# A change to a kernel

A Trainium2 kernel in raw Bass. Each change is traced through the code before it is run; then its result is given, and at the end why.

## The inputs

From the reference program:

~~~python
D_MODEL = 1024
BATCH = 1
SEQ = 256
DEPTH = 1
D_RNN = 1024
RNN_BLOCKS = 8
RNN_BW = D_RNN // RNN_BLOCKS
CONV_W = 4
LRU_C = 8.0
N_HEADS = 8
HEAD_DIM = 128
D_ATTN = N_HEADS * HEAD_DIM
MOBA_BLOCK = 256
MOBA_TOPK = 3
Q_CHUNK = 32
N_BRANCH = 2
D_FF = 2816
FFN_CONV_W = 3
D_IN = 2 * D_RNN + 3 * D_ATTN + N_BRANCH * D_MODEL
EPS = 1e-6
NEG = -1e30
ROPE_THETA = 10000.0
BLOCK = 128
HEAD_DIM_2 = 64
SWA_HEADS = 8
SWA_KV_HEADS = 2
SWA_GROUP = SWA_HEADS // SWA_KV_HEADS
WINDOW = 128
MLA_HEADS = 8
MLA_NOPE_DIM = 64
MLA_ROPE_DIM = 32
MLA_V_DIM = 64
MLA_QK_DIM = MLA_NOPE_DIM + MLA_ROPE_DIM
Q_LORA_RANK = 384
KV_LORA_RANK = 256
D_FF_2 = -(-8 * D_MODEL // (3 * 256)) * 256
IN_SIZES = [
    SWA_HEADS * HEAD_DIM_2,
    SWA_KV_HEADS * HEAD_DIM_2,
    SWA_KV_HEADS * HEAD_DIM_2,
    Q_LORA_RANK,
    KV_LORA_RANK,
    MLA_ROPE_DIM,
    D_MODEL,
    D_MODEL,
]
IN_WIDTH = int(sum(IN_SIZES))
IN_OFFSETS = [int(v) for v in np.cumsum(IN_SIZES)[:-1]]
def setup_inputs(seed=0):
    out = dict(first_inputs(seed))
    for name, value in second_inputs(seed + 1).items():
        if name != "x":
            out[name + "_2"] = value
    return out
def setup_inputs(seed=0):
    import zlib
    import numpy as np
    out = dict(_drawn_inputs(seed))
    spreads = {}
    factors = {'norm1_g': 6.286,
     'conv_b': 3.466,
     'b_r': 8.0,
     'b_i': 8.0,
     'q_norm_g': 8.0,
     'k_norm_g': 8.0,
     'norm2_g': 3.353,
     'ffn_conv_b': 8.0,
     'mix_norm_g_2': 8.0,
     'swa_sinks_2': 165.083,
     'q_norm_g_2': 8.0,
     'kv_norm_g_2': 8.0,
     'ffn_norm_g_2': 13.455,
     'final_norm_g_2': 23.969}
    for name, (base, spread) in spreads.items():
        noise = np.random.default_rng([zlib.crc32(name.encode()), seed]).standard_normal(out[name].shape)
        drawn = base * np.exp(spread * noise) if base else spread * noise
        out[name] = __import__('jax').numpy.asarray(drawn.astype(out[name].dtype))
    for name, factor in factors.items():
        out[name] = (out[name] * factor).astype(out[name].dtype)
    return out
~~~

## The kernel

This version passes the check below. Parts that the changes do not touch are left out, as marked.

~~~python
import numpy as np
import concourse.bass as bass
from concourse import mybir
from contextlib import ExitStack
P = 128
SEQ = 256
HALVES = SEQ // P
D = 1024
KD = D // P
FF = 2816
FT = FF // P
HEADS = 8
SLAB = 2048
WIDE = SLAB // KD
RING = 3
# ... lines 16 to 53 left out
S_XR, S_G, S_RI, S_Q, S_K, S_V, S_GATE, S_PR, S_PA, S_OUT = 0, 4, 8, 9, 13, 17, 21, 29, 33, 37
S_RNN = S_Q + 1
S2_SEQ, S2_GA, S2_UQ, S2_UKV, S2_GB = FFN1 + 33, FFN1 + 39, FFN1 + 43, FFN1 + 45, FFN1 + 46
S2_OSWA, S2_OMLA, S2_OUT = FFN1 + 50, FFN1 + 52, FFN1 + 54
FIRST_PIECES = ((0, 1), (1, 2), (2, 3), (3, 4), (4, 6), (6, 8))
FIRST_PIECE_OF = (0, 1, 2, 3, 4, 4, 5, 5)
HEAD, CHUNK = 192, SEQ + 2 * WIDE
# ... lines 61 to 114 left out
    banks, last, before = [], {}, []
# ... lines 116 to 150 left out
PAIR_N = {2: 0, 3: 1, 4: 2, 9: 4, 10: 5, 11: 6, 12: 7}
# ... lines 152 to 160 left out
def pair(p):
    return HEADS + p + 1
def program(nc, t):
    f32, f32r = mybir.dt.float32, mybir.dt.float32r
    ALU, ACT, AX = mybir.AluOpType, mybir.ActivationFunctionType, mybir.AxisListType.X
    with ExitStack() as ctx:
# ... lines 167 to 170 left out
        raw = [sb(f"raw{i}", [P, SLAB]) for i in range(RING)]
        whi = [sb(f"whi{i}", [P, SLAB], f32r) for i in range(RING)]
        wlo = [sb(f"wlo{i}", [P, SLAB], f32r) for i in range(RING)]
# ... lines 174 to 177 left out
        pairs = [(ACT0[:, :, 0:SEQ], ACT0[:, :, SEQ:2 * SEQ]),
                 (sb("ahi1", [P, KD, SEQ], f32r), sb("alo1", [P, KD, SEQ], f32r)),
                 (ACT2[:, :, 0:SEQ], ACT2[:, :, SEQ:2 * SEQ])]
        XA = sb("xa", [P, SLAB])
        GG = sb("gg", [P, SLAB])
        VV = sb("vv", [P, SLAB])
        QK = sb("qk", [P, 2 * SLAB])
# ... lines 185 to 229 left out
        q_s = QK[:, 0:SLAB].rearrange("p (h d) -> p h d", h=HALVES)
        k_s = QK[:, SLAB:2 * SLAB].rearrange("p (h d) -> p h d", h=HALVES)
# ... lines 232 to 250 left out
        act_parts = [tuple(a[:, 2 * i:2 * i + 2, :] for a in pairs[1]) for i in range(2)]
        fing = XA[:, 0:D]
        outp = GG[:, :].rearrange("p (h d) -> p h d", h=HALVES)
        pp = [ctx.enter_context(nc.psum_tensor(f"pp{i}", [P, 2, 512], f32)) for i in range(4)]
        ps = [pp[i // 2][:, i % 2, :] for i in range(8)]
        UP, GATE = pp[3], pp[0]
        def strip_banks(strip):
            return (ps[6], ps[7]) if strip % 2 == 0 else (ps[4], ps[5])
        PST, PSS, PSPT, PSPV, PSA, PSB = ps[2], (ps[3], ps[7]), (ps[4], ps[6]), ps[5], ps[6], ps[7]
        PSM = (ps[6], ps[7], ps[4], ps[5])
# ... lines 261 to 265 left out
        def bank_halves(g):
            return ps[BANK[g]][:, :].rearrange("p (m n) -> p m n", m=2)
        def merged_bank(i):
            return PSM[i % 4][:, :].rearrange("p (m n) -> p m n", m=2)
        def merged_tiles(i):
            return slice(2 * (i % 4), 2 * (i % 4) + 2)
        PSS2 = pp[3]
        PSKR, PSQR = ps[2][0:ROPE, SEQ:2 * SEQ], ps[3]
# ... lines 274 to 279 stand in the diff
        def sums_bank(n):
            return PSA if n == 0 else ps[3]
        first_in = [sem(f"first_in{i}") for i in range(len(FIRST_PIECES) + 2)]
        in_misc, in_fing, out_done = sem("in_misc"), sem("in_fing"), sem("out_done")
        raw_in = [sem(f"raw_in{i}") for i in range(RING)]
        hi_ready, lo_ready, down_used = sem("hi_ready"), sem("lo_ready"), sem("down_used")
        group_done = sem("group_done")
# ... lines 287 to 302 left out
        aT, aTe, aS, aM, aE, aN, aPT, aPTe, aPV, aH, aL = (sem(n) for n in (
# ... lines 304 to 322 left out
        def used_value(s):
            if s == S_XR:
# ... lines 325 to 338 left out
        def x_value(n, c):
# ... lines 340 to 343 left out
            return bank_free["dve"], emptied(GROUP_OF[((S_OUT if n == 1 else S2_OUT) + c // 2, 0)])[1]
        def raw_value(s):
            return 16 * (s // RING)
        @block.sync
        def _(sp_eng):
            e = sp_eng
            def load(s):
                if s >= RING + 2:
                    e.wait_ge(lo_ready, s - RING + 1)
                n = slab_columns(s)
                e.dma_start(raw[s % RING][:, 0:n], t["slabs"][s][:, 0:n]).then_inc(raw_in[s % RING], 16)
            def load_at(s, slot):
                e.wait_ge(lo_ready, s - RING + 1)
                e.dma_start(raw[slot][:, :], t["slabs"][bass.ds(s, 1)].rearrange("o p n -> p (o n)")).then_inc(
                    raw_in[slot], 16)
            def ffn(base, then=None):
# ... lines 360 to 363 left out
                with e.Fori(1, STEPS) as j:
                    for i in range(3):
                        load_at(j * 3 + (base - 1 + i), (base + 2 + i) % RING)
                load(base + 3 * STEPS - 1)
            for i, (c0, c1) in enumerate(FIRST_PIECES):
                cols = slice(HEAD + CHUNK * c0 if c0 else 0, HEAD + CHUNK * c1)
                e.dma_start(FIRST[:, cols], t["first"][:, cols]).then_inc(first_in[i], 16)
            for i in range(2):
                cols = slice(1024 * i, 1024 * i + 1024)
                e.dma_start(raw[2][:, cols], t["slabs"][2][:, cols]).then_inc(first_in[len(FIRST_PIECES) + i], 16)
            for s in range(RING, 2 * RING):
# ... lines 375 to 381 left out
            for s in range(2 * RING, FFN1):
# ... lines 383 to 397 left out
        def _(e):
# ... lines 399 to 403 left out
            def hi(slot, raw_v, used):
                e.wait_ge(raw_in[slot], raw_v)
                if used:
                    e.wait_ge(*used)
                e.activation(whi[slot][:, :], raw[slot][:, :], ACT.Copy).then_inc(hi_ready, 1)
            def pre(s):
                if s < SLABS:
                    hi(s % RING, raw_value(s), used_value(s - RING) if s >= RING else None)
            def free_bank(ins):
                ins.then_inc(bank_free["act"], 1)
            def norm_hi(n, gains, h_dst, chunks):
                for c in chunks:
                    e.wait_ge(*x_value(n, c))
                    e.activation(h_dst[:, c, :], X[:, c, :], ACT.Copy, scale=gains[:, c:c + 1]).then_inc(h_hi, 1)
# ... lines 418 to 425 left out
            def att(step):
                u = unit_of(step)
                if u is not None:
# ... lines 429 to 432 left out
                    e.activation(qT[:, b, :], PST[:, 0:SEQ], ACT.Copy)
                    e.activation(kT[:, b, :], PST[:, SEQ:2 * SEQ], ACT.Copy, scale=qkg[:, :]).then_inc(aTe, 1)
                u = unit_of(step - LAG_PT)
                if u is not None:
# ... lines 437 to 439 left out
                    e.activation(pT[:, u % 2, :], PSPT[u % 2][:, 0:3 * P], ACT.Copy).then_inc(aPTe, 1)
                u = unit_of(step - LAG_PV)
                if u is not None:
                    e.wait_ge(aPV, u + 1)
                    e.activation(pairs[2][0][:, u, :], PSPV[:, 0:SEQ], ACT.Copy).then_inc(aH, 1)
                u = unit_of(step - LAG_E)
                if u is not None:
# ... lines 447 to 449 left out
                    for h, cols in ((0, slice(0, P)), (1, slice(P, 3 * P))):
                        ins = e.activation(pr[:, u % 3, cols], sm[:, u % 2, cols], ACT.Exp,
# ... lines 452 to 454 left out
            def pair_turned(p):
                e.wait_ge(aT, pair(p))
                e.wait_ge(aS, pair(p) - 1)
                if p == 0:
                    ins = e.activation(qkT[:, 0, :, :], PST[:, :].rearrange("p (i n) -> p i n", i=2), ACT.Copy)
                else:
                    ins = e.activation(qkT[:, 0, 0, :], PST[:, 0:SEQ], ACT.Copy)
                ins.then_inc(aTe, 1)
            def rope_key_out():
                e.wait_ge(rope_kT, 1)
                e.activation(k_m[NOPE:MLA_D, 0, :], PSKR, ACT.Copy).then_inc(rope_k0, 1)
# ... lines 466 to 468 left out
            def rope_query_out(r):
                e.wait_ge(rope_qT, 1)
                e.activation(q_m[NOPE:MLA_D, r:r + 5:4, :],
                             PSQR[ROPE * r:ROPE * r + ROPE, :].rearrange("p (j n) -> p j n", j=2),
                             ACT.Copy).then_inc(rope_q_act, 1)
            def pair_probs(p):
                e.wait_ge(aPT, pair(p))
                e.wait_ge(aPV, max(HEADS, pair(p) - 2))
# ... lines 477 to 483 stand in the diff
                for i in range(2):
                    for h, cols in ((0, slice(0, P)), (1, slice(P, 3 * P))):
                        ins = e.activation(x[:, i, cols], x[:, i, cols], ACT.Exp, bias=nb2[:, i, h:h + 1],
                                           scale=(64 if p < 4 else MLA_D) ** -0.5,
                                           accum_out=sums2[:, i, h:h + 1])
                if p < 4:
# ... lines 490 to 493 left out
            def hi_part(dst, src, done):
                e.activation(dst, src, ACT.Copy).then_inc(hi_ready if done else first_hi, 1)
            e.wait_ge(first_in[0], 16)
            for k in range(KD):
                norm_hi(0, pcol[:, G1:G1 + KD], pairs[0][0], (k,))
                if k:
                    hi_part(whi[k // 4][:, 512 * (k % 4):512 * (k % 4) + 512], chunks[:, k, SEQ:], k % 4 == 3)
                if k in (3, 5):
                    squares(0, k // 2 - 1)
            for i in range(2):
                squares(0, 2 + i)
                cols = slice(1024 * i, 1024 * i + 1024)
                e.wait_ge(first_in[len(FIRST_PIECES) + i], 16)
                hi_part(whi[2][:, cols], raw[2][:, cols], i == 1)
# ... lines 508 to 512 left out
            def xa_parts(s):
                e.wait_ge(xa_ready, s + 1)
                e.activation(pairs[1][0][:, 2 * s:2 * s + 2, :], xa[:, 2 * s:2 * s + 2, :], ACT.Copy).then_inc(xa_hi, 1)
            for s in range(S_XR, S_G):
# ... lines 517 to 526 left out
                if s < S_XR + 2:
# ... lines 528 to 536 left out
            for i in range(8):
                g = GROUP_OF[(S_RI, i)]
                e.wait_ge(group_done, g + 1)
                for m in range(2):
                    blk = 2 * (i % 4) + m
                    dst = (T0 if i < 4 else T1)[:, blk, :]
                    ins = e.activation(dst, ps[BANK[g]][:, SEQ * m:SEQ * m + SEQ], ACT.Tanh, scale=0.5,
# ... lines 544 to 555 left out
            def evac_strip(s, dst, col):
# ... lines 557 to 559 left out
                for h, bank in enumerate(strip_banks(strip_of(s))):
                    free_bank(e.activation(dst[:, h, col:col + width], bank[:, 0:width], ACT.Copy,
# ... lines 562 to 602 left out
            def turned_hi(i):
                e.wait_ge(m_T, i + 1)
                e.activation(pairs[0][0][:, merged_tiles(i), :], merged_bank(i), ACT.Copy).then_inc(m_hi, 1)
# ... lines 606 to 625 left out
            def ffn(which, base, n0, func):
                g_up = GROUP_OF[(base, 0)]
                free0 = emptied(g_up)[1]
                def cross(j, i, dst, banks):
                    e.wait_ge(group_done, j * 2 + (g_up + i + 1))
                    e.activation(dst, banks[:, :, SEQ:2 * SEQ], ACT.Copy).then_inc(f_cross, 1)
                def post(j, pre_a, pre_b, pre_c, last=False):
# ... lines 633 to 648 left out
                    e.activation(act_parts[last][0], actf, ACT.Copy).then_inc(f_hi, 1)
# ... lines 650 to 662 left out
            def rows(c, h):
                e.wait_ge(down_bank, 2 * c + h + 1)
                e.activation(outp[:, h, 512 * c:512 * c + 512], ps[2 + 2 * h + c][:, :], ACT.Copy).then_inc(rows_out, 1)
# ... lines 666 to 692 left out
            def cq_parts(r):
                e.wait_ge(cq_T, r + 1)
                for c in CQ_ROUND[r]:
                    e.activation(pairs[1][0][:, c, :], PSCQ[r][:, SEQ * (c % 2):SEQ * (c % 2) + SEQ],
                                 ACT.Copy, scale=pcol[:, QLG + c:QLG + c + 1]).then_inc(cq_hi, 1)
            def uq_evac(s, i):
                g = GROUP_OF[(s, i)]
                e.wait_ge(group_done, g + 1)
                if s > S2_UQ:
                    free_bank(e.activation(qrr[:, i, :], ps[BANK[g]][:, 0:HEADS * ROPE], ACT.Copy))
                elif i == 0:
                    for dst, src in nope_parts(q_m, ps[BANK[g]], i):
                        ins = e.activation(dst, src, ACT.Copy)
                    free_bank(ins)
            def kv_evac(i):
                g = GROUP_OF[(S2_UKV, i)]
                e.wait_ge(group_done, g + 1)
                if i < 2:
                    for dst, src in nope_parts(k_m, ps[BANK[g]], i):
                        ins = e.activation(dst, src, ACT.Copy)
                else:
                    ins = e.activation(vb[:, i - 2, :], ps[BANK[g]][:, :], ACT.Copy)
                free_bank(ins)
            for s in range(S2_GA, FFN2):
                turn, scores, probs, values = pairs_at(s)
                if turn is not None:
# ... lines 719 to 724 left out
                if values is not None:
# ... lines 726 to 736 left out
                if probs is not None:
# ... lines 738 to 747 left out
                gated = gate_strip(s) is not None and half_strip(s)
                if gated:
                    gate(s, 0)
                if scores is not None and s != S2_UQ + 1:
# ... lines 752 to 754 left out
                if s in (S2_OMLA + 1, S2_OUT):
                    for i in range(2):
                        turned_hi(4 + 2 * (s - S2_OMLA - 1) + i)
                last = s in (S2_OUT - 1, FFN2 - 1)
                if S2_OUT <= s < FFN2 - 1:
                    pre(s + 3)
                if s >= S2_OUT:
                    i = s - S2_OUT
                    norm_hi(3, pcol[:, FFNG:FFNG + KD], pairs[2][0], (2 * i, 2 * i + 1))
# ... lines 764 to 767 left out
            def square_sum(h, c):
                e.wait_ge(down_bank, 4 + 2 * h + c + 1)
                e.activation(VV[:, 0:512], ps[2 + 2 * h + c][:, :], ACT.Square,
# ... lines 771 to 783 left out
            e.activation(outp[:, 1, 0:512], outp[:, 1, 0:512], ACT.Copy, scale=finr[:, 1:2]).then_inc(y_scaled, 1)
# ... lines 785 to 787 left out
        def _(e):
            count = [0]
            def link(ins):
                count[0] += 1
                ins.then_inc(dve_step, 1)
                e.wait_ge(dve_step, count[0])
            def lo(s, slot):
                e.wait_ge(hi_ready, s + 1)
                e.tensor_tensor(wlo[slot][:, :], raw[slot][:, :], whi[slot][:, :].bitcast(f32),
                                ALU.subtract).then_inc(lo_ready, 1)
# ... lines 798 to 803 stand in the diff
                e.wait_ge(sq_ready, 4 * n + i + 1)
                ins = e.tensor_tensor(SQ[:, 0:2, :], SQ[:, 0:2, :], SQ[:, 2 * i:2 * i + 2, :], ALU.add)
                if i == 3 and n in (0, 2):
                    ins.then_inc(sq_fold, 1)
                    return
                link(ins)
                if i == 3:
                    e.tensor_tensor(SQ[:, 0, :], SQ[:, 0, :], SQ[:, 1, :], ALU.add).then_inc(sq_fold, 1)
            def norm_lo(n, gains, lo_dst, hi_src, chunks):
                for c in chunks:
                    e.wait_ge(*x_value(n, c))
                    e.wait_ge(h_hi, KD * n + c + 1)
                    e.scalar_tensor_tensor(lo_dst[:, c, :], X[:, c, :], gains[:, c:c + 1],
                                           hi_src[:, c, :].bitcast(f32), ALU.mult, ALU.subtract).then_inc(h_lo, 1)
# ... lines 818 to 825 left out
            def normed(g, dst):
                e.wait_ge(group_done, g + 1)
                e.tensor_tensor(dst, ps[BANK[g]][:, :].rearrange("p (m n) -> p m n", m=2), bc2(rstd_bc[:, :], 2),
                                ALU.mult).then_inc(bank_free["dve"], 1)
            def att(step):
                u, un, ul = (unit_of(step - lag) for lag in (LAG_S, LAG_N, LAG_PV))
                if un is not None:
# ... lines 833 to 837 left out
                if u is not None:
# ... lines 839 to 845 left out
                if ul is not None:
                    e.wait_ge(aH, ul + 1)
                    e.tensor_tensor(pairs[2][1][:, ul, :], PSPV[:, 0:SEQ], pairs[2][0][:, ul, :].bitcast(f32),
                                    ALU.subtract).then_inc(aL, 1)
            def pair_norm(p):
                e.wait_ge(aE, pair(p))
                x = soft[p % 2]
                if p < 4:
                    link(e.tensor_tensor(sums2[:, :, :], sums2[:, :, :], esink2[:, :, :], ALU.add))
                link(e.reciprocal(rinv2[:, :, :], sums2[:, :, :]))
                for h, cols in ((0, slice(0, P)), (1, slice(P, 3 * P))):
                    r = rinv2[:, :, h:h + 1].to_broadcast([P, 2, P * (h + 1)])
                    ins = e.tensor_tensor(x[:, 0:2, cols], x[:, 0:2, cols], r, ALU.mult)
                ins.then_inc(aN, 1)
            def pair_max(p):
                e.wait_ge(aS, pair(p))
                e.wait_ge(aPT, pair(p) - 2)
# ... lines 863 to 866 left out
                link(e.reduce_max(mx2[:, :, 1], x[:, :, P:3 * P], AX))
                if p < 4:
                    sink, minus = (sinks[:, i, :].rearrange("p (i c) -> p i c", i=2)[:, :, p:p + 1].to_broadcast(
                        [P, 2, 2]) for i in range(2))
                    link(e.scalar_tensor_tensor(nb2[:, :, :], mx2[:, :, :], -(64 ** -0.5), minus, ALU.mult, ALU.min))
                    e.tensor_tensor(zs2[:, :, :], nb2[:, :, :], sink, ALU.add).then_inc(aM, 1)
# ... lines 873 to 881 stand in the diff
            e.memset(ones[:, :], 1.0).then_inc(consts, 1)
            e.wait_ge(first_in[0], 16)
            def lo_part(slot, cols, src, i, done):
                if i:
                    e.wait_ge(*((hi_ready, slot + 1) if done else (first_hi, i)))
                e.tensor_tensor(wlo[slot][:, cols], src, whi[slot][:, cols].bitcast(f32),
                                ALU.subtract).then_inc(lo_ready if done else first_lo, 1)
            e.tensor_copy(whi[0][:, 0:512], chunks[:, 0, SEQ:]).then_inc(dve_hi, 1)
            e.wait_ge(dve_hi, 1)
            for k in range(KD):
                norm_lo(0, pcol[:, G1:G1 + KD], pairs[0][1], pairs[0][0], (k,))
                lo_part(k // 4, slice(512 * (k % 4), 512 * (k % 4) + 512), chunks[:, k, SEQ:], k - k // 4, k % 4 == 3)
            for i in range(2):
                cols = slice(1024 * i, 1024 * i + 1024)
                lo_part(2, cols, raw[2][:, cols], KD - 2, i == 1)
# ... lines 897 to 917 left out
            for s in range(S_XR, S_G):
# ... lines 919 to 995 left out
            def branch(s, h, quarters=False):
# ... lines 997 to 1010 left out
                for q in range(2):
                    last = e.scalar_tensor_tensor(dst[:, q, :], dst[:, q, :], 1.0, bank_halves(g)[:, q, :], ALU.add,
# ... lines 1013 to 1022 left out
            def turned_lo(i):
                e.wait_ge(m_hi, i + 1)
                e.tensor_tensor(pairs[0][1][:, merged_tiles(i), :], merged_bank(i),
                                pairs[0][0][:, merged_tiles(i), :].bitcast(f32), ALU.subtract).then_inc(m_lo, 1)
# ... lines 1027 to 1065 left out
            def ffn(which, base, n0, n):
# ... lines 1067 to 1080 left out
                def post(j, pre_a, pre_b, pre_c, last=False):
# ... lines 1082 to 1114 left out
                    e.tensor_tensor(act_parts[last][1], actf, act_parts[last][0].bitcast(f32), ALU.subtract).then_inc(f_lo, 1)
# ... lines 1116 to 1121 left out
                with e.Fori(1, STEPS - 1) as j:
                    s = j * 3 + (base - 1)
                    post(j, lambda: lo(s + 3, (base + 2) % RING), lambda: lo(s + 4, (base + 3) % RING),
                         lambda: lo(s + 5, (base + 4) % RING))
# ... lines 1126 to 1132 left out
            for c in range(2):
                add_rows(2 * c)
                add_rows(2 * c + 1)
                norm_lo(2, pcol[:, MIXG:MIXG + KD], pairs[0][1], pairs[0][0], range(4 * c, 4 * c + 4))
# ... lines 1137 to 1139 left out
            def rope_queries(a):
# ... lines 1141 to 1154 left out
                e.tensor_tensor(dst[:, :, :, 0:32], t0, t1, ALU.subtract)
# ... lines 1156 to 1170 left out
            def cq_parts(r):
                e.wait_ge(cq_hi, (2, 4, 5)[r])
                for c in CQ_ROUND[r]:
                    e.scalar_tensor_tensor(pairs[1][1][:, c, :],
                                           PSCQ[r][:, SEQ * (c % 2):SEQ * (c % 2) + SEQ],
                                           pcol[:, QLG + c:QLG + c + 1],
                                           pairs[1][0][:, c, :].bitcast(f32), ALU.mult,
                                           ALU.subtract).then_inc(cq_lo, 1)
            def kv_evac(i):
                g = GROUP_OF[(S2_UKV, i)]
                e.wait_ge(group_done, g + 1)
                if i < 2:
                    for dst, src in nope_parts(k_m, ps[BANK[g]], i):
                        ins = e.tensor_copy(dst, src)
                else:
                    ins = e.tensor_copy(vb[:, i - 2, :], ps[BANK[g]][:, :])
                ins.then_inc(bank_free["dve"], 1)
            def uq_evac():
                g = GROUP_OF[(S2_UQ, 1)]
                e.wait_ge(group_done, g + 1)
                for dst, src in nope_parts(q_m, ps[BANK[g]], 1):
                    ins = e.tensor_copy(dst, src)
                ins.then_inc(bank_free["dve"], 1)
            def rope_query_out(r):
                e.wait_ge(rope_qT, 1)
                e.tensor_copy(q_m[NOPE:MLA_D, r:r + 5:4, :],
                              PSQR[ROPE * r:ROPE * r + ROPE, :].rearrange("p (j n) -> p j n", j=2)).then_inc(rope_q_dve, 1)
            for s in range(S2_GA, FFN2):
                _, scores, _, values = pairs_at(s)
                normal = PAIR_N.get(s - S2_GA)
# ... lines 1201 to 1210 stand in the diff
                if S2_OSWA <= s < S2_OMLA:
                    branch(s, 0)
                if scores is not None:
                    pair_max(scores)
                if early_att(s) and not late_cut(s) and s < S2_OUT - 1:
                    pre(s + 2)
                if s == S2_GA + 1:
# ... lines 1218 to 1221 left out
                if s == S2_UKV:
                    pair_norm(3)
# ... lines 1224 to 1230 left out
                if S2_OMLA <= s < S2_OUT:
                    for h in range(HALVES):
                        split = (s, h) == (S2_OUT - 1, 1)
                        branch(s, h, split)
                        if not split:
                            merge(s - S2_OMLA, h)
# ... lines 1237 to 1246 stand in the diff
                    if s == S2_OUT:
                        pre(s + 2)
                    if s < FFN2 - 1:
                        pre(s + 3)
                    norm_lo(3, pcol[:, FFNG:FFNG + KD], pairs[2][1], pairs[2][0], (2 * i, 2 * i + 1))
                    if i > 1:
# ... lines 1253 to 1262 left out
            def out_bank(h, c):
                cols = slice(512 * c, 512 * c + 512)
                e.scalar_tensor_tensor(outp[:, h, cols], ps[2 + 2 * h + c][:, :], finr[:, h:h + 1],
                                       fing[:, cols], ALU.mult, ALU.mult).then_inc(y_ready, 1)
# ... lines 1267 to 1270 left out
            e.tensor_tensor(outp[:, 1, 0:512], ps[4][:, :], fing[:, 0:512], ALU.mult).then_inc(y_gained, 1)
# ... lines 1272 to 1274 left out
        def _(e):
# ... lines 1276 to 1279 left out
            for s in range(S_XR, S_G):
                e.wait_ge(xa_hi, s + 1)
                e.tensor_tensor(pairs[1][1][:, 2 * s:2 * s + 2, :], xa[:, 2 * s:2 * s + 2, :],
                                pairs[1][0][:, 2 * s:2 * s + 2, :].bitcast(f32), ALU.subtract).then_inc(xa_lo, 1)
            e.wait_ge(group_done, GROUP_OF[(S_RI, 7)] + 1)
            for m in range(KD):
                ya = rnn_t[:, 2 + m % 2, :]
                e.wait_ge(ya_ready, m + 1)
                e.tensor_copy(pairs[1][0][:, m, :], ya).then_inc(ya_hi, 1)
                e.wait_ge(ya_hi, m + 1)
                e.tensor_tensor(pairs[1][1][:, m, :], ya, pairs[1][0][:, m, :].bitcast(f32),
                                ALU.subtract).then_inc(ya_lo, 1)
# ... lines 1292 to 1296 left out
            def rotate(src1, src2, dst1, dst2, cos, sin, n, w, done=None):
# ... lines 1298 to 1305 left out
                link(e.tensor_tensor(dst1, t3(0), t3(1), ALU.subtract))
# ... lines 1307 to 1331 left out
        def _(e):
            def three(out, lhs, rhs, first, last, between=None):
                e.matmul(out, lhs[0], rhs[0], start=first, stop=False, skip_group_check=True)
                if between:
                    between()
                e.matmul(out, lhs[0], rhs[1], start=False, stop=False, skip_group_check=True)
                return e.matmul(out, lhs[1], rhs[0], start=False, stop=last, skip_group_check=True)
            def bank_ready(g):
# ... lines 1340 to 1342 left out
                elif s == S2_UQ + 1:
                    if i:
                        e.wait_ge(aTe, pair(3))
# ... lines 1346 to 1348 left out
                elif (s, i) == (S2_UKV, 2):
                    e.wait_ge(aL, pair(1))
                elif s == S2_OSWA + 1:
                    e.wait_ge(aL, pair(5 if i else 3))
                elif BEFORE[g] is not None:
# ... lines 1354 to 1366 left out
            def feature_pairs(out, slot, ready, act=ACT2):
                for k in range(KD):
# ... lines 1369 to 1372 left out
                    for m in range(2):
                        ins = e.matmul(out[:, m, 0:SEQ], w[m][1], act[:, k, 0:SEQ], start=False, stop=k == KD - 1,
                                       skip_group_check=True)
# ... lines 1376 to 1408 left out
            def att(step):
                u = unit_of(step)
                if u is not None:
# ... lines 1412 to 1422 left out
                if u is not None:
# ... lines 1424 to 1433 left out
                if u is not None:
# ... lines 1435 to 1441 left out
                if u is not None:
                    e.wait_ge(aPTe, u + 1)
                    if u >= 1:
                        e.wait_ge(aL, u)
                    v = [v_s[:, h, P * u:P * u + P] for h in range(2)]
                    e.matmul(PSPV[:, 0:SEQ], v[0], pT[:, u % 2, 0:SEQ], start=True, stop=False,
                             skip_group_check=True)
                    e.matmul(PSPV[:, P:SEQ], v[1], pT[:, u % 2, SEQ:3 * P], start=False, stop=True,
                             skip_group_check=True).then_inc(aPV, 1)
            def pair_turn(p):
                e.wait_ge(aTe, pair(p) - 1)
# ... lines 1453 to 1462 left out
            def rope_key_turn():
                e.wait_ge(rope_k, 1)
                e.wait_ge(aTe, pair(2))
# ... lines 1466 to 1477 left out
            def pair_scores(p):
                if p < 4:
                    e.wait_ge(aTe, pair(p))
# ... lines 1481 to 1490 left out
                e.wait_ge(aM, pair(p) - 1)
                for cols, mine, keys in ((slice(0, P), slice(0, P), slice(0, P)),
                                         (slice(P, 3 * P), slice(P, SEQ), slice(0, SEQ))):
                    for i in range(2):
# ... lines 1495 to 1498 left out
                        ins = e.matmul(PSS2[:, i, cols], q[:, mine], k[:, keys], start=True, stop=True)
                ins.then_inc(aS, 1)
            def pair_turn_probs(p):
                e.wait_ge(aN, pair(p))
                e.wait_ge(aPTe, pair(p) - 1)
# ... lines 1504 to 1509 left out
                ins.then_inc(aPT, 1)
            def pair_values(p0):
                e.wait_ge(aPTe, pair(p0 + 1))
                if p0 == 0:
                    e.wait_ge(cq_lo, 5)
                elif p0 != 4:
# ... lines 1516 to 1522 stand in the diff
                                v = u2[:, h, OFF_VA + 64 * i:OFF_VA + 64 * i + 64]
                            else:
# ... lines 1525 to 1531 stand in the diff
                    pair_turn(0)
                if s == S2_OMLA:
                    pair_values(6)
            def pairs_second(s):
                _, scores, probs, _ = pairs_at(s)
                turn, _, _, values = pairs_at(s + 1)
                if scores is not None:
# ... lines 1539 to 1543 left out
                if values is not None and s + 1 < S2_OMLA:
                    pair_values(values)
                if probs is not None:
# ... lines 1547 to 1563 left out
            def half_strips(s, act, ready, hook):
                half = half_strip(s)
                for h in range(HALVES):
# ... lines 1567 to 1572 left out
                    else:
                        pairs_second(s)
                        if hook:
                            hook()
# ... lines 1577 to 1580 left out
                    for k in range(4):
                        if h == 0:
                            ready(4 * half + k)
                        ins = three(ps[BANK[g]][:, :], tuple(a[:, 4 * half + k, P * h:P * h + P] for a in act),
                                    weights(s % RING, k, slice(0, 512), 512), k == 0 and half == 0,
                                    k == 3 and half == 1)
                    ins.then_inc(group_done, 1)
            def slab(s, act, layout="feature", ready=always, hook=None):
                if s > 2:
                    e.wait_ge(lo_ready, s + 1)
                slot = s % RING
                kind = PLAN[s][1]
                if half_strip(s) is not None:
                    half_strips(s, act, ready, hook)
                    return
                if kind == "strip":
                    strips(s, act, lambda k: (hook() if hook and k % 4 == 2 else None, ready(k)))
                    return
                n = sum(1 for x in GROUPS if x[0] == s)
                for i in range(n):
                    g = GROUP_OF[(s, i)]
                    bank_ready(g)
                    out = ps[BANK[g]]
                    def at(k, i=i):
                        if (i, k) == (0, 0):
                            pairs_first(s)
                        if (i, k) == ((0, 4) if n == 1 else (n // 2, 0)):
# ... lines 1608 to 1614 stand in the diff
                        ready(k)
                    if kind == "blocks":
                        for m in range(2):
                            blk = 2 * (i % 4) + m
                            c = 1024 * (i // 4) + P * blk
                            ins = three(out[:, SEQ * m:SEQ * m + SEQ], tuple(w[slot][:, c:c + P] for w in (whi, wlo)),
                                        (act[0][:, blk, :], act[1][:, blk, :]), m == 0, True)
                    elif out_slab(s) is not None:
                        ins = feature_pairs(out_pair(s), slot, at, ACT0)
                    elif layout == "feature" and kind == "cols":
                        ins = feature_tiles(out, slot, KD, WIDE, act, [(0, 0), (P, SEQ)], ready=at)
                    elif S2_OSWA <= s < S2_OUT:
                        ins = positions(out, slot, 4, 512, act, slice(0, 512), [(i, 0)],
                                        k0=4 if s >= S2_OMLA else 0, ready=at)
                    elif kind == "nope" or (kind == "kv" and i < 2):
                        ins = feature_tiles(out, slot, 3 if kind == "nope" else 2, HEADS * NOPE, act,
                                            [(2 * P * i, 0), (2 * P * i + P, SEQ)], k0=0 if kind == "nope" else 3,
                                            ready=at)
                    elif kind == "rope":
                        ins = positions(out, slot, 3, HEADS * ROPE, act, slice(0, HEADS * ROPE), [(i, 0)], ready=at)
                    else:
                        ins = positions(out, slot, 2, HEADS * VD, act, slice(0, HEADS * VD), [(i - 2, 0)], k0=3,
                                        ready=at, w0=2)
                    ins.then_inc(group_done, 1)
            def first_pair():
                for k in range(KD):
                    slot, last = k // 4, k == KD - 1
                    tiles = [(ps[m // 2][:, SEQ * (m % 2):SEQ * (m % 2) + SEQ],
                              weights(slot, k % 4, slice(P * m, P * m + P), 512)) for m in range(4)]
                    e.wait_ge(h_hi, k + 1)
                    e.wait_ge(*((hi_ready, slot + 1) if k % 4 == 3 else (first_hi, k - k // 4) if k else (dve_hi, 1)))
                    for m, (out, w) in enumerate(tiles):
                        e.matmul(out, w[0], pairs[0][0][:, k, :], start=k == 0 and m % 2 == 0, stop=False,
                                 skip_group_check=True)
                    e.wait_ge(h_lo, k + 1)
                    for out, w in tiles:
                        e.matmul(out, w[0], pairs[0][1][:, k, :], start=False, stop=False, skip_group_check=True)
                    e.wait_ge(*((lo_ready, slot + 1) if k % 4 == 3 else (first_lo, k - k // 4 + 1)))
                    for m, (out, w) in enumerate(tiles):
                        ins = e.matmul(out, w[1], pairs[0][0][:, k, :], start=False, stop=last, skip_group_check=True)
# ... lines 1655 to 1659 left out
            for i in range(WARM):
                e.matmul(ps[5][:, 0:P], ones[:, :], ones[:, :], start=True, stop=True)
            first_pair()
            for s in range(S_XR + 2, FFN1):
                if s == S_G:
                    e.wait_ge(rstd_ready, 1)
                    for h in range(HALVES):
                        ins = e.matmul(PSB[:, h:h + 1], rstd_bc[0:1, P * h:P * h + P], ones[0:1, 0:1], start=True,
                                       stop=True, skip_group_check=True)
# ... lines 1669 to 1676 left out
                ready = {
                    S_PR: lambda k: e.wait_ge(ya_lo, k + 1),
                    S_PR + 1: lambda k: e.wait_ge(ya_lo, k + 1),
                    S_PA: lambda k: e.wait_ge(aL, k + 1),
                    S_PA + 1: lambda k: e.wait_ge(aL, k + 1),
                    S_OUT: lambda k: merge_ready(0, k),
                }.get(s, always)
                act = pairs[1] if s == S_RI or S_PR <= s < S_PA else pairs[2] if S_PA <= s < S_OUT else pairs[0]
                slab(s, act, "position" if S_Q <= s < S_GATE else "feature", ready,
                     (lambda: sums(0)) if s == S_XR + 2 else None)
# ... lines 1687 to 1695 left out
            def ffn(which, base, n, n0):
                act = pairs[2]
                g_up = GROUP_OF[(base, 0)]
                free0 = emptied(g_up)[1]
                def turned():
                    for c in range(KD):
                        e.wait_ge(*x_value(n, c))
                        for h in range(HALVES):
                            e.matmul(ps[2 + 2 * h + c // 4][:, P * (c % 4):P * (c % 4) + P],
                                     X[:, c, P * h:P * h + P], ident[:, :], start=(c % 4 == 0), stop=False,
                                     is_transpose=True, skip_group_check=True)
                def wide(j, s, slot, i, free, ready=always):
                    e.wait_ge(lo_ready, s + 1)
                    free()
                    feature_pairs((UP, GATE)[i], slot, ready).then_inc(group_done, 1)
                def down(j, s, slot, first=False, last=False):
                    e.wait_ge(lo_ready, s + 1)
# ... lines 1713 to 1760 left out
            for s in range(S2_SEQ, FFN2):
                ready = {
# ... lines 1763 to 1766 left out
                    S2_OSWA: lambda k: e.wait_ge(aL, pair(k)),
                    S2_OMLA: lambda k: e.wait_ge(aL, pair(4 + k)),
                    S2_OUT: lambda k: merge_ready(1, k),
                }.get(s, always)
                hook = {S2_SEQ + 2: lambda: sums(2),
# ... lines 1772 to 1829 left out
    before = np.where(k > q, 0.0, NEG)
# ... lines 1831 to 1854 left out
~~~

## The check

Each version is built for the chip and then run in the instruction-level simulator with its race detector on. The run must end, and the outputs must be finite and agree with the reference within bounds. A version can fail by a data race, a semaphore race, a deadlock, NaN or inf, wrong values, a read of memory that it has not written, or a refusal by the build. The simulator fills memory that was never written with NaN and refuses most reads of bytes that still belong to an earlier tile. The race detector takes semaphore waits and drains, with what follows from them, as order. Queue order serves between TensorE's matmuls and transposes, except in the row-tile case below; on another engine it does not order a compute instruction's write after an earlier compute instruction's read, whatever the distance. It also counts as data races, when nothing orders them, two engines on one PSUM bank and 32-partition quadrant, reads included; two matmuls from different row tiles of one tiling mode into one bank and quadrant; and two Pool instructions in which different Q7 cores both read or both write the same 16 partitions, the cores being counted from each operand's start partition. A wait on an engine's compute instruction covers its earlier compute instructions. Most reads of SBUF or PSUM bytes last written under another tensor's name are refused, padding included.

## Change 1, to the kernel above

~~~diff
--- before.py
+++ after.py
@@ -274,6 +274,7 @@
         PSPT2 = pp[2][:, :, :].rearrange("p b n -> p (b n)")
         PSPV2 = {p: ps[b][:, :].rearrange("p (u n) -> p u n", u=2) for p, b in ((0, 3), (2, 2), (4, 3), (6, 2))}
         pair_pT = pT, VV[:, 1280:2048].rearrange("p (u n) -> p u n", u=2)
+        PSPVL = ps[5][:, 0:SEQ]
         PSX = (ps[0], ps[1], ps[2], ps[3])
         PSCQ = (ps[3], ps[4], ps[3])
         soft = (sm, pr)
@@ -477,7 +478,11 @@
                 e.activation(pair_pT[p % 2].rearrange("p u n -> p (u n)"), PSPT2[:, 0:6 * P], ACT.Copy).then_inc(aPTe, 1)
             def pair_hi(p):
                 e.wait_ge(aPV, pair(p + 1))
-                e.activation(pairs[2][0][:, p:p + 2, :], PSPV2[p], ACT.Copy).then_inc(aH, 2)
+                if p < 6:
+                    e.activation(pairs[2][0][:, p:p + 2, :], PSPV2[p], ACT.Copy).then_inc(aH, 2)
+                    return
+                for i in range(2):
+                    e.activation(pairs[2][0][:, p + i, :], (PSPV2[p][:, 0, :], PSPVL)[i], ACT.Copy).then_inc(aH, 1)
             def pair_exp(p):
                 e.wait_ge(aM, pair(p))
                 x = soft[p % 2]
@@ -798,6 +803,14 @@
             def pre(s):
                 if s < SLABS:
                     lo(s, s % RING)
+            def lo_half(s, i):
+                cols = slice(SLAB // 2 * i, SLAB // 2 * i + SLAB // 2)
+                slot = s % RING
+                e.wait_ge(hi_ready, s + 1)
+                ins = e.tensor_tensor(wlo[slot][:, cols], raw[slot][:, cols], whi[slot][:, cols].bitcast(f32),
+                                      ALU.subtract)
+                if i:
+                    ins.then_inc(lo_ready, 1)
             def bc2(ap, n):
                 return ap.unsqueeze(1).to_broadcast([P, n, SEQ])
             def fold(n, i):
@@ -873,9 +886,15 @@
                 else:
                     e.tensor_scalar(nb2[:, :, :], mx2[:, :, :], -(MLA_D ** -0.5), None, ALU.mult).then_inc(aM, 1)
             def pair_lo(p):
-                e.wait_ge(aH, pair(p + 1))
-                e.tensor_tensor(pairs[2][1][:, p:p + 2, :], PSPV2[p], pairs[2][0][:, p:p + 2, :].bitcast(f32),
-                                ALU.subtract).then_inc(aL, 2)
+                if p < 6:
+                    e.wait_ge(aH, pair(p + 1))
+                    e.tensor_tensor(pairs[2][1][:, p:p + 2, :], PSPV2[p], pairs[2][0][:, p:p + 2, :].bitcast(f32),
+                                    ALU.subtract).then_inc(aL, 2)
+                    return
+                for i in range(2):
+                    e.wait_ge(aH, pair(p + i))
+                    e.tensor_tensor(pairs[2][1][:, p + i, :], (PSPV2[p][:, 0, :], PSPVL)[i], pairs[2][0][:, p + i, :].bitcast(f32),
+                                    ALU.subtract).then_inc(aL, 1)
             e.memset(epst[:, :], EPS)
             for b in range(2):
                 e.memset(xrp[:, b, :, 0:KW - 1], 0.0)
@@ -1201,10 +1220,10 @@
                 if s - S2_GA == ROPE_Q_TURN + 1:
                     rope_query_out(1)
                     rope_query_out(3)
+                if normal is not None:
+                    pair_norm(normal)
                 if values is not None:
                     pair_lo(values)
-                if normal is not None:
-                    pair_norm(normal)
                 if s == S2_UKV:
                     kv_evac(0)
                     pre(s + 1)
@@ -1237,10 +1256,11 @@
                         if s == S2_OUT - 1 and h == 0:
                             for i in range(2):
                                 turned_lo(4 + i)
+                            lo_half(S2_OUT + 1, 0)
                 if s == S2_OUT:
                     for i in range(2):
                         turned_lo(6 + i)
-                    pre(s + 1)
+                    lo_half(s + 1, 1)
                 if S2_OUT <= s < FFN2:
                     i = s - S2_OUT
                     residual(s, i)
@@ -1516,7 +1536,7 @@
                     who, n = emptied(GROUP_OF[(S2_UKV, 3) if p0 == 2 else (S2_OSWA + 1, 0)])
                     e.wait_ge(bank_free[who], n)
                 for p in (p0, p0 + 1):
-                    out = PSPV2[p0][:, p - p0, :]
+                    out = PSPVL if p == 7 else PSPV2[p0][:, p - p0, :]
                     for h, mine, keys in ((0, slice(0, SEQ), slice(0, SEQ)), (1, slice(P, SEQ), slice(SEQ, 3 * P))):
                         for i in range(2):
                             if p < 4:
@@ -1525,7 +1545,7 @@
                                 c = P * (p - 4) + 64 * i
                                 v = vb[:, h, c:c + 64]
                             ins = e.matmul(out[64 * i:64 * i + 64, mine], v, pair_pT[p % 2][:, i, keys],
-                                           start=(p, h) == (p0, 0), stop=h == 1, skip_group_check=True)
+                                           start=h == 0 and p in (p0, 7), stop=h == 1, skip_group_check=True)
                     ins.then_inc(aPV, 1)
             def pairs_first(s):
                 if s == S2_GA + 1:
@@ -1608,7 +1628,7 @@
                             pairs_second(s)
                         if (s, i, k) == (S2_OMLA + 1, 1, 0):
                             merge_turn(2)
-                        if hook and (i, k) == (0, 4):
+                        if hook and (i, k) == (0, 5 if s == S_XR + 2 else 4):
                             hook()
                         if s == 2 and k % 4 == 0:
                             e.wait_ge(*((lo_ready, 3) if k else (first_lo, KD - 1)))
~~~

### Trace

1. The diff, hunk by hunk.
 - a. New view `PSPVL = ps[5][:, 0:SEQ]`, bank 5, columns 0 to 255.
 - b. ACT `pair_hi`: for p = 6, two copies, one from bank 2 and one from bank 5, `aH` +1 each.
 - c. New DVE helper `lo_half(s, i)`: half a slab (1024 columns) of `wlo`; `lo_ready` +1 only for i = 1.
 - d. DVE `pair_lo`: for p = 6, two subtractions, waits `pair(6)` and `pair(7)`, `aL` +1 each.
 - e. DVE: `pair_norm(normal)` moves before `pair_lo(values)`.
 - f. DVE: `lo_half(S2_OUT + 1, 0)` in iteration S2_OUT-1 at h = 0; `lo_half(s + 1, 1)` replaces `pre(s + 1)` at S2_OUT.
 - g. TensorE `pair_values`: p = 7 writes `PSPVL`, with `start` true at h = 0 for p0 and for 7.
 - h. TensorE: the hook of slab 2 moves from k = 4 to k = 5.

2. Place a/g: who owned bank 5 before? `PSPT2` spans `pp[2]`, banks 4 and 5. ACT reads `PSPT2[:, 0:6 * P]`, 768 columns, so bank 5 columns 0 to 255, exactly the new bytes. Does the read of pair 7 end before the new matmul? `pair_values(6)` begins with `e.wait_ge(aPTe, pair(p0 + 1))`, and pair(7) = 8 + 7 + 1 = 16, which is that last copy's increment. Closed by that wait.

3. The accumulate flags. `start=h == 0 and p in (p0, 7)`.
 - p0 = 0, 2, 4: true only for p = p0, h = 0, as formerly. p = 7 never occurs there.
 - p0 = 6: p = 6, h = 0 starts in bank 2; p = 7, h = 0 starts in bank 5. For each, i = 0 writes partitions 0-63 and i = 1 writes 64-127. The Trainium skill's PSUM page says a first matmul clears the bank over the quadrants it writes, so i = 1 does not disturb i = 0.
 - h = 1 writes columns 128 to 255 with start false, and these were set at h = 0 over `mine` = 0:SEQ. They accumulate. Had the flag stayed as it was, p = 7 would have met the bits left by the transposes; it is changed, so the values are right.
 - Shapes: `out[64 * i:64 * i + 64, mine]` on a [128, 256] view is legal.

4. Counts of `aH` and `aL`. Before p = 6 both stand at pair(5) = 14. ACT gives 15 then 16. DVE waits `pair(p + i)` = 15, 16, and gives `aL` 15, 16. TensorE in S2_OMLA waits `aL` at pair(4+k) = 13, 14, 15, 16. Each step k uses one tile of `pairs[2]`, so 15 guards tile 6, whose lo part is the first increment. One engine makes each increment in order, so there is no ambiguous count.

5. Bank collisions among readers. DVE may read bank 2 after `aH` 15 while ACT reads bank 5. These are different banks. DVE reads bank 5 only after `aH` 16. ACT starts only after `aPV` at `pair(p + 1)` = 16, so TensorE is out of both banks. Closed.

6. Who writes bank 5 next? `PSM = (ps[6], ps[7], ps[4], ps[5])`, so merged index i = 6, 7 land in banks 4, 5. These transposes need merged rows, which need S2_OMLA groups, and S2_OMLA group 0 has already made TensorE wait for `aL` 16. `merge_turn(2)` stands at `(S2_OMLA + 1, 1, 0)`, later still. Could S2_OMLA group 0 itself sit in bank 5, opening at k = 0 with only `aL` 13? The bank table is left out. S2_OSWA+1 waits on `aL` pair(3) and pair(5), which puts its groups in banks 2 and 3. Were the pair in banks 4 and 5 in that order, group 1 would be covered by group 0's waits. No printed line puts group 0 in bank 5, so this stays a residue, not a finding.

7. Place e: can the swap deadlock? `pair_norm(p)` waits `aE` pair(p), which comes from ACT's exp after `aM` pair(p), which DVE gives in `pair_max(scores)`. `pair_max` stands after the norm in an iteration, so the scores of `normal` belong to an earlier iteration, and ACT's exp for it too. For s = S2_OSWA+1: norm 7, with scores 7 at 50 or before. TensorE's `pairs_second` issues scores before values, and `aL` of pair 5 is first awaited at group 1 of slab 51. So `aE` 16 does not hang on the postponed `pair_lo(4)`. For S2_OMLA (relative 13) `PAIR_N` has no entry.

8. Did anything lean on `aN` implying `aL`? The next users of the value banks name their own waits: `(S2_UKV, 2)` waits `aL` pair(1), `S2_OSWA + 1` waits pair(3) and pair(5), and `pair_values` at p0 = 6 waits the emptied count of (S2_OSWA+1, 0). `pair_values(4)` has no bank wait, but its bank 3 was last evacuated at `rope_query_out`, not by a moved line. The norm touches `soft`, `sums2` and `rinv2`, and none of these is in `pair_lo`. Closed.

9. Place c/f: the half slabs. Cols are 0:1024 and 1024:2048, together the former 2048. `lo_half(S2_OUT+1, 0)` waits `hi_ready` S2_OUT+2, the same value `lo` used. That `hi` waited for `used_value` of slab S2_OUT-2, so TensorE has left `wlo[slot]`. `lo_ready` rises once, with the second half; a wait on it covers the earlier half on the same engine. The reload of `raw[slot]` waits `lo_ready` ≥ S2_OUT+2, the second half again. The order of counts stays S2_OUT+1, then +2, then `pre(s + 2)`.

10. Is the earlier wait for `hi_ready` reachable? At this point DVE has not done h = 1 of S2_OUT-1. ACT's `turned_hi(6)`, `turned_hi(7)` in iteration S2_OUT need that h = 1 merge. Next to them stands `pre(s + 3)`, which is slab S2_OUT+3, with no hidden line between; hence S2_OUT+1 and +2 were issued before those turned copies. The `hi` of S2_OUT+1 needs slab S2_OMLA's groups, finished since DVE has passed `branch` for S2_OUT-1, h = 0, whose group follows them. The exact ACT line is left out, but the count order places it ahead of the dependence on h = 1.

11. Place h: slab 2. At k = 4, `e.wait_ge(lo_ready, 3)` now precedes `sums(0)`. That count comes from `lo_part(2, ..., i == 1)`, fed by ACT's `hi_part(..., i == 1)`. On ACT neither waits for sums, and `lo_part` needs only `hi_ready` 3. Is `at(5)` ever called? Slab 2 goes through `feature_tiles` with `KD` and `ready=at`, so every k is visited. The sums bank is `PSA`, bank 6, with the later reader still behind the sums' own increment. Only the place in the queue shifts by one k.

12. Weighing. No printed line gives a race, a wrong count or a cycle. The riskiest new access is the p = 7 matmul into bank 5, closed before it by `e.wait_ge(aPTe, pair(p0 + 1))` and after it by S2_OMLA's waits up to `aL` 16. The residues are the unseen bank table and the unseen ACT line of `hi` for S2_OUT+1. The forecast is a pass.

Verdict before the run: it passes the check (chance of passing: 85 in 100).

### Result

The version passed the check. It also gave the right result on a Trainium2 chip.

## Why change 1 passed

A near version failed with a data race:

~~~text
PsumBankConflict: PSUM bank conflict (core 0): DVE READ(pp1) and the earlier Activation READ(pp1) both use PSUM bank 2, partitions 0-31, and nothing orders them: the earlier instruction is Activation instruction #416 and engine DVE is only synchronized with Activation instructions through #415.
Prior Instruction I-1033 : ACT Activation out=[dt.float32r@ahilo2_set+3584:[[4096, 128], [1, 256]]] in=[dt.float32@pp1_set+256:[[1024, 128], [1, 256]], 0, 1, 0] func=ActivationFunctionType.Copy  update:S[yb_hi]++1
[cut]
~~~

From that version to this one:

~~~diff
--- before.py
+++ after.py
@@ -275,4 +275,5 @@
         PSPV2 = {p: ps[b][:, :].rearrange("p (u n) -> p u n", u=2) for p, b in ((0, 3), (2, 2), (4, 3), (6, 2))}
         pair_pT = pT, VV[:, 1280:2048].rearrange("p (u n) -> p u n", u=2)
+        PSPVL = ps[5][:, 0:SEQ]
         PSX = (ps[0], ps[1], ps[2], ps[3])
         PSCQ = (ps[3], ps[4], ps[3])
@@ -482,5 +483,5 @@
                     return
                 for i in range(2):
-                    e.activation(pairs[2][0][:, p + i, :], PSPV2[p][:, i, :], ACT.Copy).then_inc(aH, 1)
+                    e.activation(pairs[2][0][:, p + i, :], (PSPV2[p][:, 0, :], PSPVL)[i], ACT.Copy).then_inc(aH, 1)
             def pair_exp(p):
                 e.wait_ge(aM, pair(p))
@@ -893,5 +894,5 @@
                 for i in range(2):
                     e.wait_ge(aH, pair(p + i))
-                    e.tensor_tensor(pairs[2][1][:, p + i, :], PSPV2[p][:, i, :], pairs[2][0][:, p + i, :].bitcast(f32),
+                    e.tensor_tensor(pairs[2][1][:, p + i, :], (PSPV2[p][:, 0, :], PSPVL)[i], pairs[2][0][:, p + i, :].bitcast(f32),
                                     ALU.subtract).then_inc(aL, 1)
             e.memset(epst[:, :], EPS)
@@ -1536,5 +1537,5 @@
                     e.wait_ge(bank_free[who], n)
                 for p in (p0, p0 + 1):
-                    out = PSPV2[p0][:, p - p0, :]
+                    out = PSPVL if p == 7 else PSPV2[p0][:, p - p0, :]
                     for h, mine, keys in ((0, slice(0, SEQ), slice(0, SEQ)), (1, slice(P, SEQ), slice(SEQ, 3 * P))):
                         for i in range(2):
@@ -1545,5 +1546,5 @@
                                 v = vb[:, h, c:c + 64]
                             ins = e.matmul(out[64 * i:64 * i + 64, mine], v, pair_pT[p % 2][:, i, keys],
-                                           start=(p, h) == (p0, 0), stop=h == 1, skip_group_check=True)
+                                           start=h == 0 and p in (p0, 7), stop=h == 1, skip_group_check=True)
                     ins.then_inc(aPV, 1)
             def pairs_first(s):
~~~

The weak place is the last pair's evacuation, now one tile at a time. `pair_hi(6)` issues its copies of tiles 6 and 7 in turn, each with `aH` +1, and DVE's `pair_lo(6)` starts on tile 6 at `pair(6)` = 15, possibly while ACT still copies tile 7.

In the near version both tiles sat in `PSPV2[6]`, halves of bank 2. The named ACT read has input `pp1_set+256` and output offset 3584 = 7 × 512: tile 7. The partner DVE read is not named; it is likely the tile 6 subtraction. Columns were disjoint and both accesses were reads. The deciding rule, in the message and on the Trainium skill's PSUM page, is that two engines may not use one bank and quadrant unordered, reads included.

Here `PSPVL = ps[5][:, 0:SEQ]` puts tile 7 in bank 5, so the overlap uses two banks; DVE reads bank 5 only at `aH` 16, and ACT starts only at `aPV` 16.

The new bank is free because `e.wait_ge(aPTe, pair(p0 + 1))`, 16, covers the copy of bank 5's transposed probabilities. `start=h == 0 and p in (p0, 7)` gives bank 5 its own first matmul.

For p < 6, `pair_lo` waits for `pair(p + 1)`, after ACT's single copy, which protected the former code.

The trace in hindsight. The forecast was right. Step 5 decided it: different banks for the overlapping reads, with `aH` 16 and `aPV` 16 around them; steps 2 and 3 closed the new bank's entry and flags. 

`PSM[i % 4]` also puts i = 2, 3 in banks 4, 5, but at S_OUT, long before the accesses of step 6. Step 6 rests on the unseen bank table. Step 7's place for scores 7, step 8's last user of bank 3, step 10's ACT order and step 11's per-k calls and sums reader rest on left-out lines. The pass settles these doubts for the simulated run, and the chip gave the right result.

To carry over. When a joint PSUM evacuation is split so that a second engine starts on the first part, check that the parts lie in different banks or quadrants, or that the two reads are ordered, since two unordered reads of disjoint columns in one bank and quadrant still conflict. A part moved to another bank has to be ordered after that bank's last reader in the quadrants it writes, and where earlier matmuls or transposes left bits there, it needs a `start` that clears them, its own or an earlier one in that bank and those quadrants, or, on trn2, a memset of the region to 0 and no `start` on any matmul.
